# Retuned job schedule: parameter loads moved to the GpSimd DMA queue, row scaling moved to ScalarE, and one modulation GEMV deferred into the output projection

A Trainium2 kernel in Tile, reviewed for correctness before it was run.

## The reference

~~~python
import math
import jax, jax.numpy as jnp
from jax import lax
import numpy as np
D_MODEL = 2048
BATCH = 1
SEQ = 256
DEPTH = 1
N_MIXERS = 4
GROUP_WIDTH = D_MODEL // N_MIXERS
N_HEADS_GLA = 4
N_HEADS_GDN = 4
N_POOL_GROUPS = 4
N_HEADS_FOX = 4
HEAD_DIM = GROUP_WIDTH // 4
GLA_KEY_DIM = HEAD_DIM // 2
GLA_GATE_RANK = 16
GLA_GATE_TAU = 16.0
GDN_CONV = 4
POOL_WINDOWS = (2, 4, 8, 16)
POOL_GROUP_DIM = GROUP_WIDTH // N_POOL_GROUPS
CHUNK = 64
FOX_BLOCK = 128
D_FF = 256 * int(math.ceil(8 * D_MODEL / 3 / 256))
FFN_CONV = 3
EPS = 1e-6
IN_SPLITS = (
    N_HEADS_GLA * GLA_KEY_DIM,
    N_HEADS_GLA * GLA_KEY_DIM,
    GROUP_WIDTH,
    GROUP_WIDTH,
    GLA_GATE_RANK,
    3 * GROUP_WIDTH,
    GROUP_WIDTH,
    N_HEADS_GDN,
    N_HEADS_GDN,
    GROUP_WIDTH,
    GROUP_WIDTH,
    GROUP_WIDTH,
    GROUP_WIDTH,
    N_HEADS_FOX,
)
IN_WIDTH = sum(IN_SPLITS)
SPLIT_IDX = tuple(sum(IN_SPLITS[:i + 1]) for i in range(len(IN_SPLITS) - 1))
kernel_name = "hybrid_parallel_heads_block"
def rmsnorm(x, w):
    xf = x.astype(jnp.float32)
    y = xf * lax.rsqrt(jnp.mean(xf * xf, axis=-1, keepdims=True) + EPS)
    return (y * w.astype(jnp.float32)).astype(x.dtype)
def l2norm(x):
    return x * lax.rsqrt(jnp.sum(x * x, axis=-1, keepdims=True) + EPS)
def causal_dwconv(x, w):
    width, T = w.shape[0], x.shape[1]
    xp = jnp.pad(x, ((0, 0), (width - 1, 0), (0, 0)))
    return sum(xp[:, j:j + T] * w[j] for j in range(width))
def gla_mixer(q, k, v, g_out, g_lr, w_lr, b_lr, norm_w):
    B, T, _ = q.shape
    H, dk, dv, C = N_HEADS_GLA, GLA_KEY_DIM, HEAD_DIM, CHUNK
    N = T // C
    logg = jax.nn.log_sigmoid(g_lr @ w_lr + b_lr) / GLA_GATE_TAU
    to_c = lambda t, d: jnp.transpose(t.reshape(B, N, C, H, d), (1, 0, 3, 2, 4))
    qc, kc, vc = to_c(q * dk ** -0.5, dk), to_c(k, dk), to_c(v, dv)
    bcum = jnp.cumsum(to_c(logg, dk), axis=3)
    causal = jnp.tril(jnp.ones((C, C), bool))[:, :, None]
    def step(S, inp):
        qi, ki, vi, bi = inp
        diff = bi[:, :, :, None, :] - bi[:, :, None, :, :]
        decay = jnp.exp(jnp.where(causal, diff, -jnp.inf))
        att = jnp.einsum('bhtd,bhsd,bhtsd->bhts', qi, ki, decay)
        o = jnp.einsum('bhts,bhsv->bhtv', att, vi) + jnp.einsum('bhtd,bhdv->bhtv', qi * jnp.exp(bi), S)
        blast = bi[:, :, -1:, :]
        S = S * jnp.exp(blast)[:, :, 0, :, None] + jnp.einsum('bhsd,bhsv->bhdv', ki * jnp.exp(blast - bi), vi)
        return S, o
    S0 = jnp.zeros((B, H, dk, dv), jnp.float32)
    _, o = lax.scan(step, S0, (qc, kc, vc, bcum))
    o = jnp.transpose(o, (1, 0, 3, 2, 4)).reshape(B, T, H, dv)
    o = rmsnorm(o, norm_w) * jax.nn.silu(g_out.reshape(B, T, H, dv))
    return o.reshape(B, T, H * dv)
def gated_deltanet_mixer(qkv, g_out, beta_in, a_in, conv_w, a_log, dt_bias, norm_w):
    B, T, _ = qkv.shape
    H, d, C = N_HEADS_GDN, HEAD_DIM, CHUNK
    N = T // C
    qkv = jax.nn.silu(causal_dwconv(qkv, conv_w))
    q, k, v = jnp.split(qkv, 3, axis=-1)
    q = l2norm(q.reshape(B, T, H, d)) * d ** -0.5
    k = l2norm(k.reshape(B, T, H, d))
    v = v.reshape(B, T, H, d)
    beta = jax.nn.sigmoid(beta_in)
    g = -jnp.exp(a_log) * jax.nn.softplus(a_in + dt_bias)
    to_c = lambda t: jnp.moveaxis(t.reshape(B, N, C, H, -1), 3, 1)
    qc, kc, vc = to_c(q), to_c(k), to_c(v)
    bc = to_c(beta[..., None])
    gcum = jnp.cumsum(to_c(g[..., None])[..., 0], axis=-1)
    incl = jnp.tril(jnp.ones((C, C), bool))
    strict = jnp.tril(jnp.ones((C, C), bool), -1)
    decay = jnp.exp(jnp.where(incl, gcum[..., :, None] - gcum[..., None, :], -jnp.inf))
    kbeta = kc * bc
    lmat = jnp.where(strict, jnp.einsum('bhnid,bhnjd->bhnij', kbeta, kc) * decay, 0.0)
    rhs = jnp.concatenate([vc * bc, kbeta * jnp.exp(gcum)[..., None]], axis=-1)
    sol = lax.linalg.triangular_solve(lmat + jnp.eye(C, dtype=lmat.dtype), rhs,
                                      left_side=True, lower=True, unit_diagonal=True)
    u, w = sol[..., :d], sol[..., d:]
    attn = jnp.einsum('bhnid,bhnjd->bhnij', qc, kc) * decay
    def step(S, inp):
        q_i, k_i, u_i, w_i, a_i, g_i = inp
        v_new = u_i - jnp.einsum('bhck,bhkv->bhcv', w_i, S)
        o = (jnp.einsum('bhck,bhkv->bhcv', q_i * jnp.exp(g_i)[..., None], S)
             + jnp.einsum('bhij,bhjv->bhiv', a_i, v_new))
        g_last = g_i[..., -1:]
        S = S * jnp.exp(g_last)[..., None] + jnp.einsum(
            'bhck,bhcv->bhkv', k_i * jnp.exp(g_last - g_i)[..., None], v_new)
        return S, o
    xs = tuple(jnp.moveaxis(t, 2, 0) for t in (qc, kc, u, w, attn, gcum))
    S0 = jnp.zeros((B, H, d, d), jnp.float32)
    _, o = lax.scan(step, S0, xs)
    o = jnp.moveaxis(jnp.moveaxis(o, 0, 2), 1, 3).reshape(B, T, H, d)
    o = rmsnorm(o, norm_w) * jax.nn.silu(g_out.reshape(B, T, H, d))
    return o.reshape(B, T, H * d)
def pool_mixer(u, w_grp, scale):
    B, T, Cw = u.shape
    cs = jnp.pad(jnp.cumsum(u, axis=1), ((0, 0), (1, 0), (0, 0)))
    pos = jnp.arange(1, T + 1, dtype=jnp.float32)
    outs = []
    for gi, win in enumerate(POOL_WINDOWS):
        sl = slice(gi * POOL_GROUP_DIM, (gi + 1) * POOL_GROUP_DIM)
        csg = cs[:, :, sl]
        lower = jnp.pad(csg[:, :T - win + 1], ((0, 0), (win - 1, 0), (0, 0)))
        mean = (csg[:, 1:] - lower) / jnp.minimum(pos, float(win))[None, :, None]
        outs.append(mean - u[:, :, sl])
    dlt = jnp.stack(outs, axis=2)
    y = jnp.einsum('btgc,gcd->btgd', dlt, w_grp).reshape(B, T, Cw)
    return y * scale
def forgetting_attention(q, k, v, f_in, f_bias):
    B, T, _ = q.shape
    H, d = N_HEADS_FOX, HEAD_DIM
    heads = lambda t: jnp.moveaxis(t.reshape(B, T, H, d), 2, 1)
    q, k, v = heads(q) * d ** -0.5, heads(k), heads(v)
    F = jnp.cumsum(jnp.moveaxis(jax.nn.log_sigmoid(f_in + f_bias), 2, 1), axis=-1)
    outs = []
    for i in range(T // FOX_BLOCK):
        s0, e = i * FOX_BLOCK, (i + 1) * FOX_BLOCK
        logits = (jnp.einsum('bhqd,bhkd->bhqk', q[:, :, s0:e], k[:, :, :e])
                  + F[:, :, s0:e, None] - F[:, :, None, :e])
        mask = jnp.arange(s0, e)[:, None] >= jnp.arange(e)[None, :]
        p = jax.nn.softmax(jnp.where(mask, logits, -jnp.inf), axis=-1)
        outs.append(jnp.einsum('bhqk,bhkd->bhqd', p, v[:, :, :e]))
    o = jnp.concatenate(outs, axis=2)
    return jnp.moveaxis(o, 1, 2).reshape(B, T, H * d)
def conv_ffn(h, w_gate, w_up, conv_w, conv_b, w_down):
    gate = causal_dwconv(h @ w_gate, conv_w) + conv_b
    return (jax.nn.silu(gate) * (h @ w_up)) @ w_down
def setup_inputs(seed: int = 0) -> dict:
    key = jax.random.key(seed)
    ks = iter(jax.random.split(key, 32))
    nrm = lambda shape, s: jax.random.normal(next(ks), shape, jnp.float32) * s
    L, D, F = DEPTH, D_MODEL, D_FF
    x = nrm((BATCH, SEQ, D), 1.0)
    c = nrm((BATCH, D), 1.0)
    w_mod = nrm((L, D, 6 * D), 0.5 * D ** -0.5)
    b_mod = nrm((L, 6 * D), 0.02)
    norm_mix = 1.0 + nrm((L, D), 0.1)
    norm_ffn = 1.0 + nrm((L, D), 0.1)
    w_in = nrm((L, D, IN_WIDTH), D ** -0.5)
    gla_w_lr = nrm((L, GLA_GATE_RANK, N_HEADS_GLA * GLA_KEY_DIM), GLA_GATE_RANK ** -0.5)
    gla_b_lr = nrm((L, N_HEADS_GLA * GLA_KEY_DIM), 0.1)
    gla_norm = 1.0 + nrm((L, HEAD_DIM), 0.1)
    gdn_conv = nrm((L, GDN_CONV, 3 * GROUP_WIDTH), GDN_CONV ** -0.5)
    gdn_a_log = jnp.log(jax.random.uniform(next(ks), (L, N_HEADS_GDN), jnp.float32, 1.0, 16.0))
    dt = jnp.exp(jax.random.uniform(next(ks), (L, N_HEADS_GDN), jnp.float32, math.log(1e-3), math.log(1e-1)))
    gdn_dt_bias = dt + jnp.log(-jnp.expm1(-dt))
    gdn_norm = 1.0 + nrm((L, HEAD_DIM), 0.1)
    pool_w = nrm((L, N_POOL_GROUPS, POOL_GROUP_DIM, POOL_GROUP_DIM), POOL_GROUP_DIM ** -0.5)
    pool_scale = 1.0 + nrm((L, GROUP_WIDTH), 0.1)
    fox_f_bias = 2.0 + nrm((L, N_HEADS_FOX), 0.5)
    w_out = nrm((L, D, D), D ** -0.5)
    ffn_w_gate = nrm((L, D, F), D ** -0.5)
    ffn_w_up = nrm((L, D, F), D ** -0.5)
    ffn_conv_w = nrm((L, FFN_CONV, F), FFN_CONV ** -0.5)
    ffn_conv_b = nrm((L, F), 0.02)
    ffn_w_down = nrm((L, F, D), F ** -0.5)
    norm_final = 1.0 + nrm((D,), 0.1)
    return {"x": x, "c": c, "w_mod": w_mod, "b_mod": b_mod, "norm_mix": norm_mix, "norm_ffn": norm_ffn,
            "w_in": w_in, "gla_w_lr": gla_w_lr, "gla_b_lr": gla_b_lr, "gla_norm": gla_norm,
            "gdn_conv": gdn_conv, "gdn_a_log": gdn_a_log, "gdn_dt_bias": gdn_dt_bias, "gdn_norm": gdn_norm,
            "pool_w": pool_w, "pool_scale": pool_scale, "fox_f_bias": fox_f_bias, "w_out": w_out,
            "ffn_w_gate": ffn_w_gate, "ffn_w_up": ffn_w_up, "ffn_conv_w": ffn_conv_w,
            "ffn_conv_b": ffn_conv_b, "ffn_w_down": ffn_w_down, "norm_final": norm_final}
def reference(x, c, w_mod, b_mod, norm_mix, norm_ffn, w_in, gla_w_lr, gla_b_lr, gla_norm,
              gdn_conv, gdn_a_log, gdn_dt_bias, gdn_norm, pool_w, pool_scale, fox_f_bias, w_out,
              ffn_w_gate, ffn_w_up, ffn_conv_w, ffn_conv_b, ffn_w_down, norm_final):
    B, T, D = x.shape
    f32 = lambda t: t.astype(jnp.float32)
    cond = jax.nn.silu(c)
    for l in range(DEPTH):
        mod = (cond @ w_mod[l] + b_mod[l]).reshape(B, 6, D)
        sh1, sc1, g1, sh2, sc2, g2 = [mod[:, i, None, :] for i in range(6)]
        h = rmsnorm(x, norm_mix[l]) * (1.0 + sc1) + sh1
        proj = f32(h @ w_in[l])
        (gla_q, gla_k, gla_v, gla_g, gla_lr, gdn_qkv, gdn_g, gdn_b, gdn_a,
         pool_u, fox_q, fox_k, fox_v, fox_f) = jnp.split(proj, SPLIT_IDX, axis=-1)
        y_a = gla_mixer(gla_q, gla_k, gla_v, gla_g, gla_lr, f32(gla_w_lr[l]), f32(gla_b_lr[l]), gla_norm[l])
        y_b = gated_deltanet_mixer(gdn_qkv, gdn_g, gdn_b, gdn_a, f32(gdn_conv[l]), f32(gdn_a_log[l]),
                                   f32(gdn_dt_bias[l]), gdn_norm[l])
        y_c = pool_mixer(pool_u, f32(pool_w[l]), f32(pool_scale[l]))
        y_d = forgetting_attention(fox_q, fox_k, fox_v, fox_f, f32(fox_f_bias[l]))
        y = jnp.concatenate([y_a, y_b, y_c, y_d], axis=-1).astype(x.dtype) @ w_out[l]
        x = x + g1 * y
        h = rmsnorm(x, norm_ffn[l]) * (1.0 + sc2) + sh2
        x = x + g2 * conv_ffn(h, ffn_w_gate[l], ffn_w_up[l], ffn_conv_w[l], ffn_conv_b[l], ffn_w_down[l])
    return rmsnorm(x, norm_final)
_drawn_inputs = setup_inputs
def setup_inputs(seed=0):
    import zlib
    import numpy as np
    out = dict(_drawn_inputs(seed))
    spreads = {}
    factors = {'gla_w_lr': 3.698,
     'gla_b_lr': 8.0,
     'gla_norm': 5.074,
     'gdn_a_log': 7.095,
     'gdn_norm': 5.932,
     'pool_scale': 4.091,
     'fox_f_bias': 43.544,
     'ffn_conv_b': 8.0}
    for name, (base, spread) in spreads.items():
        noise = np.random.default_rng([zlib.crc32(name.encode()), seed]).standard_normal(out[name].shape)
        drawn = base * np.exp(spread * noise) if base else spread * noise
        out[name] = __import__('jax').numpy.asarray(drawn.astype(out[name].dtype))
    for name, factor in factors.items():
        out[name] = (out[name] * factor).astype(out[name].dtype)
    return out
~~~

## The kernel before

This version passed the check below.

Parts that the change does not touch are left out, as marked.

~~~python
from contextlib import ExitStack
import numpy as np
import concourse.bass as bass
import concourse.tile as tile
from concourse import mybir
from concourse._compat import with_exitstack
F32 = mybir.dt.float32
F32R = mybir.dt.float32r
U8 = mybir.dt.uint8
AF = mybir.ActivationFunctionType
ALU = mybir.AluOpType
AX = mybir.AxisListType
PSUM = bass.MemoryType.PSUM
P = 128
D = 2048
KT = D // P
T = 256
NT = T // P
FF = 5632
NF = FF // P
CH = 64
NC = T // CH
EPS = 1e-6
LEVELS = (1, 2, 4, 8, 16, 32)
C_GQ, C_GK, C_GV, C_GG, C_LR, C_QKV, C_DG = 0, 256, 512, 1024, 1536, 1552, 3088
C_B, C_PU, C_FQ, C_FK, C_FV, C_FF = 3600, 3608, 4120, 4632, 5144, 5656
K_ID = 0
K_INC = 128
K_SGT = K_INC + 128
K_LE = K_SGT + 128
K_ONE = K_LE + 128
K_GT = K_ONE + 128
K_NEG = K_GT + 128
K_INV = K_NEG + 128
K_LV = K_INV + 64
K_N = K_LV + 128
GROUPS = ((0, 4), (4, 4), (8, 4), (12, 4))
NG = len(GROUPS)
TAKE = (16, 12, 11)
ORDER = "gpfd"
ON_PE, PE_RATE = "s0 s1 h0", 0.38
ON_DVE, DVE_RATE = "h1 g0 g1", 0.69
def _consts():
    i = np.arange(P)
    s, t = i[:, None], i[None, :]
    same = (s // CH) == (t // CH)
    cols = [s == t, same & (s <= t), same & (s > t), s <= t, np.ones((P, P)), s > t]
    cols.append(np.where(t > s, -1e30, 0.0))
# ... lines 49 to 56 left out
def trunk_kernel(ctx: ExitStack, tc: tile.TileContext, x, c, w_mod, b_mod, norm_mix, norm_ffn, w_in,
                 gla_w_lr, gla_b_lr, gla_norm, gdn_conv, gdn_a_log, gdn_dt_bias, gdn_norm, pool_w,
                 pool_scale, fox_f_bias, w_out, ffn_w_gate, ffn_w_up, ffn_conv_w, ffn_conv_b, ffn_w_down,
                 norm_final, cst, out):
    nc = tc.nc
    V, S_, G, PE = nc.vector, nc.scalar, nc.gpsimd, nc.tensor
# ... lines 63 to 65 left out
    def rows(w):
        return w.rearrange("(k p) n -> p k n", p=P)
    wi_v, wm_v, wo_v, wg_v, wu_v, wd_v = rows(w_in), rows(w_mod), rows(w_out), rows(w_gate), rows(w_up), rows(w_down)
    keep = ctx.enter_context(tc.tile_pool(name="keep", bufs=1))
    wp = ctx.enter_context(tc.tile_pool(name="wp", bufs=3))
    def kt_(shape, name, dt=F32):
        return keep.tile(shape, dt, name=name, tag=name)
# ... lines 73 to 76 left out
    def stt(o, a, s, b, op0, op1):
        V.scalar_tensor_tensor(out=o, in0=a, scalar=s, in1=b, op0=op0, op1=op1)
    def tsc(o, a, s1, s2, op0, op1=None):
        if op1 is None:
            V.tensor_scalar(out=o, in0=a, scalar1=s1, scalar2=None, op0=op0)
        else:
            V.tensor_scalar(out=o, in0=a, scalar1=s1, scalar2=s2, op0=op0, op1=op1)
    def act(o, a, f, **kw):
        S_.activation(o, a, f, **kw)
    def split(hi, lo, src):
        S_.copy(hi, src)
        tt(lo, src, hi.bitcast(F32), ALU.subtract)
    def flat(ap):
        return ap.rearrange("p a b -> p (a b)")
    ident = kt_([P, P], "ident")
    nc.sync.dma_start(ident, cst[:, K_ID:K_ID + P])
    crow = kt_([KT, P], "crow")
    nc.sync.dma_start(crow, c[0].rearrange("(k p) -> k p", p=P))
    ones = kt_([P, P], "ones")
    V.memset(ones, 1.0)
# ... lines 97 to 101 left out
    V2 = kt_([P, 54], "V2")
    V3 = kt_([P, 3 * NF], "V3")
    CB = kt_([P, NF], "CB")
    cond = kt_([P, KT], "cond")
# ... lines 106 to 109 left out
    bigA = lambda: keep.tile([P, KT, 2 * T], F32R, name="bigA", tag="bigA")
    bigC = lambda: keep.tile([P, KT * T], F32, name="bigC", tag="bigC")
    bm = lambda i, k, n=1: V1[:, i * KT + k:i * KT + k + n]
    nmix, nffn = V1[:, 96:112], V1[:, 112:128]
    cw = lambda j, f: V2[:, j * 12 + f:j * 12 + f + 1]
    pscale, nw_gla, nw_gdn = V2[:, 48:52], V2[:, 52:53], V2[:, 53:54]
    def load(view, k0, nk, c0, n):
        wr = wp.tile([P, 1024], F32, name="wr", tag="wr", bufs=5).rearrange("p (k n) -> p k n", n=n)
        nc.sync.dma_start(wr[:, 0:nk], view[:, k0:k0 + nk, c0:c0 + n])
        return wr
    def load_split(view, k0, nk, c0, n):
        wr = load(view, k0, nk, c0, n)
        wh = wp.tile([P, 1024], F32R, name="wh", tag="wh", bufs=3).rearrange("p (k n) -> p k n", n=n)
        wl = wp.tile([P, 1024], F32R, name="wl", tag="wl", bufs=3).rearrange("p (k n) -> p k n", n=n)
# ... lines 124 to 131 left out
    def gemv(col0, done, pst=None, ready=lambda: True, bias=None):
        acc = pst() if pst else keep.tile([P, 1024], F32, name="ga", tag="ga")
# ... lines 134 to 136 left out
        for k in range(0, KT, 2):
            wms = []
            for kk in range(2):
                wms.append(wp.tile([P, 1024], F32, name="wm", tag="wm", bufs=4))
# ... lines 141 to 150 left out
            if k == KT - 2:
                while not ready():
                    yield
                with tc.high_priority():
                    if pst:
                        gr = wp.tile([P, 1024], F32, name="wr", tag="wr", bufs=5)[:, 0:512]
# ... lines 157 to 160 left out
            yield
    def to_row(dst, n0, pst):
        def f(parts):
            for j, (src, one) in enumerate(parts):
# ... lines 165 to 167 left out
        return f
    def to_col(dst, i, k0, nw, pst):
        def f(parts):
            b = pst()
# ... lines 172 to 179 left out
    with ExitStack() as ph:
        cp = ph.enter_context(tc.tile_pool(name="cp", bufs=1, reuse_waits="tile"))
        ct = cp.tile([P, K_N - P], F32, name="ct")
        mk = cp.tile([P, 2 * P * len(LEVELS)], U8, name="mk")
        K = lambda o, n=P: ct[:, o - P:o - P + n]
        up = [mk[:, P * i:P * i + P] for i in range(len(LEVELS))]
        lw = [mk[:, P * (i + len(LEVELS)):P * (i + len(LEVELS)) + P] for i in range(len(LEVELS))]
        smT = cp.tile([32, T], F32, name="smT")
        wlr = cp.tile([32, 256], F32, name="wlr")
        hrow = cp.tile([P, 12], F32, name="hrow")
        idr = cp.tile([P, P], F32R, name="idr")
        ngr = cp.tile([P, P], F32R, name="ngr")
        pr = cp.tile([P, 24, T], F32, name="pr")
        gv, fv = cp.tile([P, NT, 512], F32, name="gv"), cp.tile([P, NT, 512], F32, name="fv")
        exp_ = ph.enter_context(tc.tile_pool(name="exp", bufs=2, space=PSUM, reuse_waits="tile"))
        ext = lambda: exp_.tile([P, 512], F32, name="ext", tag="ext")
        HL = bigA()
        xnT = bigC().rearrange("p (k t) -> p k t", t=T)
        def ct_(name, shape):
            return cp.tile(shape, F32, name=name, tag=name)
        zz = [P, NT, 4]
        beta, g_, fl = ct_("beta", zz), ct_("g_", zz), ct_("fl", zz)
        def gates():
            b = ext()
            for t in range(NT):
                PE.transpose(b[:, t * 32:t * 32 + 32], smT[0:32, t * P:t * P + P], ident[0:32, 0:32])
# ... lines 206 to 209 left out
            S_.copy(z[:, :, 0:4], sm[:, :, 0:4])
            tt(z[:, :, 4:8], sm[:, :, 4:8], hrow[:, None, 4:8].broadcast_to(zz), ALU.add)
            stt(z[:, :, 8:12], sm[:, :, 8:12], -1.0, hrow[:, None, 8:12].broadcast_to(zz), ALU.mult, ALU.subtract)
            act(e, z, AF.Abs)
            act(e, e, AF.Exp, scale=-1.0)
            act(ea, hrow[:, 0:4], AF.Exp)
            tsc(d[:, :, 0:4], e[:, :, 0:4], 1.0, None, ALU.add)
            tsc(d[:, :, 4:12], e[:, :, 4:12], 2.0, None, ALU.add)
            V.reciprocal(out=d, in_=d)
            stt(beta, z[:, :, 0:4], 0.0, e[:, :, 0:4], ALU.is_ge, ALU.max)
            tt(beta, beta, d[:, :, 0:4], ALU.mult)
            tt(u, e[:, :, 4:12], d[:, :, 4:12], ALU.mult)
            tt(u2, u, u, ALU.mult)
            tsc(q, u2, 1.0 / 17, None, ALU.mult)
            for n in (15, 13, 11, 9, 7, 5, 3):
                stt(q, q, 1.0 / n, u2, ALU.add, ALU.mult)
            stt(q, q, 1.0, u, ALU.add, ALU.mult)
            tsc(q, q, 2.0, None, ALU.mult)
            stt(q, z[:, :, 4:12], 0.0, q, ALU.max, ALU.add)
            stt(g_, q[:, :, 0:4], -1.0, ea[:, None, :].broadcast_to(zz), ALU.mult, ALU.mult)
            tsc(fl, q[:, :, 4:8], -1.0, None, ALU.mult)
        with ExitStack() as st:
            sp = st.enter_context(tc.tile_pool(name="sp", bufs=1, reuse_waits="tile"))
            acp = st.enter_context(tc.tile_pool(name="acp", bufs=1, space=PSUM, reuse_waits="tile"))
            xt = sp.tile([P, NT, D], F32, name="xt")
            r1 = sp.tile([P, P], F32, name="r1")
            r2 = sp.tile([54, P], F32, name="r2")
            r3 = sp.tile([2 * NF, P], F32, name="r3")
            r4 = sp.tile([2 * NF, P], F32, name="r4")
            ssm = sp.tile([P, 4], F32, name="ssm")
            wsm = sp.tile([P, KT, 28], F32, name="wsm")
            wsh = sp.tile([P, KT, 28], F32R, name="wsh")
            wsl = sp.tile([P, KT, 28], F32R, name="wsl")
            for t in range(NT):
                nc.sync.dma_start(xt[:, t], x_v[:, t])
            nc.sync.dma_start(r1[0:96], b_mod[0].rearrange("(k p) -> k p", p=P))
            nc.sync.dma_start(r1[96:112], norm_mix[0].rearrange("(k p) -> k p", p=P))
            nc.sync.dma_start(r1[112:128], norm_ffn[0].rearrange("(k p) -> k p", p=P))
            V.memset(smT, 1.0)
            V.memset(wlr, 0.0)
            b = ext()
            PE.transpose(b[:, 0:KT], crow, ident[:KT, :KT])
            act(cond, b[:, 0:KT], AF.Silu)
            b = ext()
            PE.transpose(b[:, 0:P], r1, ident)
            S_.copy(V1, b[:, 0:P])
            tsc(V1[:, KT:2 * KT], V1[:, KT:2 * KT], 1.0, None, ALU.add)
            tsc(V1[:, 4 * KT:5 * KT], V1[:, 4 * KT:5 * KT], 1.0, None, ALU.add)
            for t in range(NT):
                act(flat(pr[:, 0:8]), xt[:, t], AF.Square, accum_out=ssm[:, t:t + 1])
            tsc(ssm[:, 2:4], ssm[:, 0:2], 1.0 / D, EPS, ALU.mult, ALU.add)
            G.tensor_tensor(out=ssm[:, 0:2], in0=ssm[:, 2:4], in1=mhalf[:, 0:2], op=ALU.pow)
            for t in range(NT):
                tsc(xt[:, t], xt[:, t], ssm[:, t:t + 1], None, ALU.mult)
            for k in range(0, KT, 2):
                b = ext().rearrange("p (k t) -> p k t", t=T)
                for kk in range(2):
                    for t in range(NT):
                        PE.transpose(b[:, kk, t * P:(t + 1) * P], xt[:, t, (k + kk) * P:(k + kk + 1) * P], ident)
                S_.copy(xnT[:, k:k + 2], b)
            acc = [acp.tile([P, 2, T], F32, name=f"acc{i}") for i in range(6)]
            for a in acc:
                V.memset(a, 0.0)
            def mods(g):
                for k0 in range(GROUPS[g][0], sum(GROUPS[g]), 4):
                    yield from mods4(k0, min(4, sum(GROUPS[g]) - k0))
            def mods4(k0, nk):
                n = nk * P
                def f(ga):
                    b = ext()
                    for i in range(2 * nk):
                        mm(b[:, i:i + 1], ga[:, i * P:i * P + P], ones[:, 0:1])
                    md = sp.tile([P, 2 * nk], F32, name="md", tag="md", bufs=2, padded_shape=[P, 16])
                    tt(md[:, 0:nk], b[:, 0:nk], bm(0, k0, nk), ALU.add)
                    tt(md[:, nk:], b[:, nk:2 * nk], bm(1, k0, nk), ALU.add)
                    tt(md[:, nk:], md[:, nk:], nmix[:, k0:k0 + nk], ALU.mult)
                    for kk in range(nk):
                        k = k0 + kk
                        h = sp.tile([P, T], F32, name="h", tag="h", bufs=2)
                        act(h, xnT[:, k], AF.Identity, scale=md[:, nk + kk:nk + kk + 1], bias=md[:, kk:kk + 1])
                        split(HL[:, k, 0:T], HL[:, k, T:], h)
                views = [wm_v[:, k, 0:2 * D].rearrange("p (s n) -> p s n", n=D)[:, :, P * k0:P * k0 + n]
                         for k in range(KT)]
                ga = keep.tile([P, 2 * n], F32, name="ga", tag="ga", padded_shape=[P, 1024])
                for k in range(KT):
                    wm = sp.tile([P, 2 * n], F32, name="wm", tag="wm", bufs=5, padded_shape=[P, 1024])
                    last_wm[0] = nc.sync.dma_start(wm.rearrange("p (s n) -> p s n", n=n), views[k])
                    accumulate(ga, wm, k)
                    if k == KT - 1:
                        with tc.high_priority():
                            f(ga)
                    yield
            def rest():
                nc.sync.dma_start(wlr[0:16], gla_w_lr[0])
                nc.sync.dma_start(wlr[28:29], gla_b_lr)
                nc.sync.dma_start(r2[0:48], gdn_conv[0].rearrange("j (k p) -> (j k) p", p=P))
                nc.sync.dma_start(r2[48:52], pool_scale[0].rearrange("(k p) -> k p", p=P))
                nc.sync.dma_start(r2[52:53], gla_norm)
                nc.sync.dma_start(r2[53:54], gdn_norm)
                nc.sync.dma_start(ct, cst[:, P:K_N])
                row = lambda ap: ap.partition_broadcast(P).rearrange("p o h -> p (o h)")
                nc.sync.dma_start(hrow[:, 0:4], row(gdn_a_log))
                nc.sync.dma_start(hrow[:, 4:8], row(gdn_dt_bias))
                nc.sync.dma_start(hrow[:, 8:12], row(fox_f_bias))
                nc.sync.dma_start(r3, ffn_conv_w[0, 0:2].rearrange("j (k p) -> (j k) p", p=P))
                nc.sync.dma_start(r4[0:NF], ffn_conv_w[0, 2].rearrange("(k p) -> k p", p=P))
                nc.sync.dma_start(r4[NF:], ffn_conv_b[0].rearrange("(k p) -> k p", p=P))
                b = ext()
                PE.transpose(b[:, 0:54], r2, ident[0:54, 0:54])
                S_.copy(V2, b[:, 0:54])
                b = ext()
                PE.transpose(b[:, 0:2 * NF], r3, ident[:2 * NF, :2 * NF])
                PE.transpose(b[:, 2 * NF:4 * NF], r4, ident[:2 * NF, :2 * NF])
                S_.copy(V3, b[:, 0:3 * NF])
                S_.copy(CB, b[:, 3 * NF:4 * NF])
                S_.copy(idr, ident)
                S_.copy(ngr, K(K_NEG))
                for i, m_ in enumerate(up + lw):
                    G.tensor_scalar(out=m_, in0=K(K_LV), scalar1=float(i + 1), scalar2=None, op0=ALU.is_equal)
            def small_load():
                nc.sync.dma_start(wsm[:, :, 0:16], wi_v[:, :, C_LR:C_LR + 16])
                nc.sync.dma_start(wsm[:, :, 16:24], wi_v[:, :, C_B:C_B + 8])
                nc.sync.dma_start(wsm[:, :, 24:28], wi_v[:, :, C_FF:C_FF + 4])
                split(wsh, wsl, wsm)
            def small():
                o = ext()[0:28, 0:T]
                for k in range(KT):
                    mm(o, wsh[:, k], HL[:, k, 0:T], start=k == 0, stop=False)
                    mm(o, wsh[:, k], HL[:, k, T:], start=False, stop=False)
                    mm(o, wsl[:, k], HL[:, k, 0:T], start=False, stop=k == KT - 1)
                S_.copy(smT[0:28], o)
            def gdn(g):
                k0, nk = GROUPS[g]
                for k2 in range(k0, k0 + nk, 2):
                    for c3 in range(3):
                        wh, wl = load_split(wi_v, k2, 2, C_QKV + 512 * c3, 512)
                        for kk in range(2):
                            k = k2 + kk
                            for f in range(4):
                                ft = c3 * 4 + f
                                o = acc[ft // 2][:, ft % 2]
                                fs = slice(f * P, f * P + P)
                                mm(o, wh[:, kk, fs], HL[:, k, 0:T], start=False, stop=False)
                                mm(o, wh[:, kk, fs], HL[:, k, T:], start=False, stop=False)
                                mm(o, wl[:, kk, fs], HL[:, k, 0:T], start=False, stop=k == KT - 1)
                        yield
            def add(dst, src, first, scale):
                if first:
                    if scale == 1.0:
                        S_.copy(dst, src)
                    else:
                        act(dst, src, AF.Copy, scale=scale)
                elif scale == 1.0:
                    tt(dst, src, dst, ALU.add)
                else:
                    stt(dst, src, scale, dst, ALU.mult, ALU.add)
            def pair(p, g0, g1):
                c0, tok, dst, scale = pairs[p]
                k0, k1 = GROUPS[g0][0], sum(GROUPS[g1 - 1])
                a = ext().rearrange("p (f t) -> p f t", t=T)
                for ka in range(k0, k1, 4):
                    kb = min(ka + 4, k1)
                    wh, wl = load_split(wi_v, ka, kb - ka, c0, 256)
                    for f in range(2):
                        for k in range(ka, kb):
                            fs = slice(f * P, f * P + P)
                            first, last = f == 0 and k == k0, k == k1 - 1
                            if tok:
                                xh, xl = HL[:, k, fs], HL[:, k, T + f * P:T + f * P + P]
                                three = ((xh, wh[:, k - ka]), (xh, wl[:, k - ka]), (xl, wh[:, k - ka]))
                            else:
                                xh, xl = HL[:, k, 0:T], HL[:, k, T:]
                                three = ((wh[:, k - ka, fs], xh), (wh[:, k - ka, fs], xl), (wl[:, k - ka, fs], xh))
                            for i, (l, r_) in enumerate(three):
                                mm(a[:, f], l, r_, start=first and i == 0, stop=last and i == 2)
                    yield
                with tc.high_priority():
                    add(dst, a, g0 == 0, scale)
            two = lambda c0, i0, sc=1.0: [(c0 + 256 * i, False, pr[:, i0 + 2 * i:i0 + 2 * i + 2], sc) for i in range(2)]
            tok = lambda c0, d: [(c0 + 256 * i, True, d[:, :, 256 * i:256 * i + 256], 1.0) for i in range(2)]
            kinds = {
                "g": [(C_GQ, False, pr[:, 0:2], CH ** -0.5), (C_GK, False, pr[:, 2:4], 1.0)] + tok(C_GV, gv) + two(C_GG, 4),
# ... lines 392 to 394 left out
            done = [0] * len(pairs)
            def extras(g):
                ps = range(len(pairs) - TAKE[g], len(pairs)) if g < NG - 1 else range(len(pairs))
                for p in ps:
                    yield from pair(p, done[p], g + 1)
                    done[p] = g + 1
            def jobs(seq, pst):
                col = pst or (ext)
                for job in seq.split():
                    kind, n = job[0], int(job[1])
                    k0, col0 = 8 * n, dict(s=4, h=3, g=2)[kind] * D + n * 1024
                    if kind == "s":
                        yield from gemv(col0, to_col(s2, 4, k0, nffn, col), pst)
                    elif kind == "h":
                        yield from gemv(col0, to_col(sh2, 3, k0, None, col), pst)
                    else:
                        yield from gemv(col0, g1_row(n, bgt), None,
                                        lambda: "gf"[n] in emitted and "s" in emitted, b_mod[:, col0:col0 + 1024])
            emitted = set()
            def marked(steps):
# ... lines 415 to 417 left out
            def g1_row(n, row):
                def f(parts):
                    name = ("gv", "fv")[n]
                    g1t[n] = cp.tile([P, 1024], F32, name=name, tag=name)
                    to_row(g1t[n], 0, row)(parts)
                return f
            bgt = lambda: bgp.tile([P, 512], F32, name="bgt", tag="bgt")
            bg = [marked(jobs(ON_PE, bgt)), jobs(ON_DVE, None)]
            for _ in mods(0):
                pass
            hold = [last_wm[0]]
            for g in range(NG):
                nxt = mods(g + 1) if g < NG - 1 else iter(())
                with tc.issue_after(hold[0].ins):
                    if g == NG - 1:
                        small()
                        gates()
                    for i, _ in enumerate(gdn(g)):
                        next(nxt, None)
                        if g == 0 and i == 2:
                            rest()
                            small_load()
                    if g == NG - 1:
                        break
                    for _ in extras(g):
                        next(nxt, None)
                for _ in nxt:
                    pass
                hold[0] = last_wm[0]
            qc = bigC()
            qkvT = qc[:, 0:12 * T].rearrange("p (f t) -> p f t", t=T)
            cvs = flat(xt).rearrange("p (f t) -> p f t", t=T)
            for b2 in (2, 3, 0, 1, 4, 5):
                S_.copy(qkvT[:, 2 * b2:2 * b2 + 2], acc[b2])
            for f0 in (4, 6, 0, 2, 8, 10):
                fts = (f0, f0 + 1)
                for ft in fts:
                    act(cvs[:, ft], qkvT[:, ft], AF.Copy, scale=cw(3, ft))
                for sh in (1, 2, 3):
                    for ft in fts:
# ... lines 458 to 460 left out
        bgp = ph.enter_context(tc.tile_pool(name="bgp", bufs=1, space=PSUM))
        oxp = ph.enter_context(tc.tile_pool(name="oxp", bufs=3, space=PSUM, reuse_waits="tile"))
        mx = ph.enter_context(ExitStack())
        gdp = mx.enter_context(tc.tile_pool(name="gdp", bufs=2, space=PSUM, reuse_waits="tile"))
        dp = mx.enter_context(tc.tile_pool(name="dp", bufs=1, reuse_waits="tile"))
        gdt = lambda: gdp.tile([P, 4, P], F32, name="gdt", tag="gdt")
        oxt = lambda: oxp.tile([P, 512], F32, name="oxt", tag="oxt")
        def dt_(name, shape):
            return dp.tile(shape, F32, name=name, tag=name)
        W4 = [P, 4, P]
        idb = ident[:, None, :].broadcast_to(W4)
        def big(name):
            return dp.tile([P, NT, 4, P], F32, name=name, tag=name)
        def part(i):
            return qc[:, i * 1024:i * 1024 + 1024].rearrange("p (t h n) -> p t h n", t=NT, h=4)
        def gated_deltanet():
            rqk = dt_("rqk", [P, NT, 8])
            b = flat(gdt())
            for ft in (4, 5, 6, 7, 0, 1, 2, 3):
                sq = dp.tile([P, T], F32, name="sq", tag="W", bufs=2, padded_shape=[P, 512])
                act(sq, qkvT[:, ft], AF.Square)
                for t in range(NT):
                    mm(b[:, t * 8 + ft:t * 8 + ft + 1], sq[:, t * P:t * P + P], ones[:, 0:1])
            tsc(rqk, b[:, 0:16].rearrange("p (t n) -> p t n", n=8), EPS, None, ALU.add)
            G.tensor_tensor(out=rqk, in0=rqk, in1=mhalf.rearrange("p (t n) -> p t n", n=8), op=ALU.pow)
            cq = dt_("cq", [P, NT, 4])
            tsc(cq, rqk[:, :, 0:4], P ** -0.5, None, ALU.mult)
            rk = rqk[:, :, 4:8]
            b = flat(gdt())
# ... lines 490 to 503 left out
            for t in range(NT):
                ts = slice(t * P, t * P + P)
                ag = dp.tile(W4, F32, name="ag", tag="W", bufs=2)
                for h in range(4):
                    act(ag[:, h], K(K_SGT), AF.Copy, scale=g_[:, t, h:h + 1])
                b = gdt()
                for h in range(4):
# ... lines 511 to 530 left out
            for li in range(1, len(LEVELS)):
                for t in range(NT):
                    W = dp.tile(W4, F32, name="W", tag="W", bufs=2)
# ... lines 534 to 604 left out
            for t in range(NT):
# ... lines 606 to 614 left out
                for h in range(4):
                    jk = dp.tile([P, P], F32, name="jk", tag="jk", bufs=2)
# ... lines 617 to 630 left out
        def gla(lp):
            lt = lambda shape, name, bufs=1, tag=None: lp.tile(shape, F32, name=name, tag=tag or name, bufs=bufs)
# ... lines 633 to 657 left out
            for li, m in enumerate(LEVELS):
# ... lines 659 to 661 left out
                E = lt(F2, "E", bufs=2)
# ... lines 663 to 732 left out
        def fox(fp):
            ft_ = lambda shape, name, bufs=1: fp.tile(shape, F32, name=name, tag=name, bufs=bufs)
            fq, fk = pr[:, 16:20], pr[:, 20:24]
            for h in range(4):
# ... lines 737 to 741 left out
                for t in range(NT):
# ... lines 743 to 755 left out
                    V.reciprocal(out=s4[:, 2:3], in_=s4[:, 1:2])
                    act(p[:, 0:n], p[:, 0:n], AF.Copy, scale=s4[:, 2:3])
                    for kk in range(t + 1):
                        PE.transpose(ptv[:, t + kk if kk == 0 else 2], p[:, kk * P:kk * P + P], ident)
                pt = ft_([P, 3, P], "pt", 2)
                S_.copy(pt, ptv)
                b = oxt()
                hs = slice(h * P, h * P + P)
                mm(b[:, 0:T], fv[:, 0, hs], flat(pt[:, 0:2]), stop=False)
                mm(b[:, P:T], fv[:, 1, hs], pt[:, 2], start=False)
                S_.copy(fq[:, h], b[:, 0:T])
        def pooling(pp):
            pw = pp.tile([P, 4, P], F32, name="pw")
            nc.sync.dma_start(pw, pool_w[0].rearrange("g c d -> c g d"))
            u = pr[:, 12:16]
            sa, sb = pp.tile([P, 4, T], F32, name="sa"), pp.tile([P, 4, T], F32, name="sb")
            cur, nxt = u, sa
            for li in range(4):
# ... lines 774 to 777 left out
                dl = pp.tile([P, T], F32, name="dl", tag="dl", bufs=2)
                hd = pp.tile([P, 16], F32, name="hd", tag="hd", bufs=2)
# ... lines 780 to 783 left out
                mm(b[:, 0:T], pw[:, li], dl)
                act(u[:, li], b[:, 0:T], AF.Copy, scale=pscale[:, li:li + 1])
                cur, nxt = nxt, (sb if nxt is sa else sa)
        ex = extras(NG - 1)
        rate, owed = (PE_RATE, DVE_RATE), [0.0, 0.0]
        def paced(steps):
            for _ in steps:
                for i in range(2):
                    owed[i] += rate[i]
                    while owed[i] >= 1:
                        owed[i] -= 1
                        with tc.issue_after(hold[0].ins):
                            next(bg[i], None)
                yield
        ex = paced(ex)
        on = gated_deltanet()
        upto = 0
        for o in ORDER:
            upto += len(kinds[o])
            while min(done[:upto]) < NG:
                next(ex, None)
            if o == "g":
                with tc.tile_pool(name="lp", bufs=1, reuse_waits="tile") as lp:
                    gla(lp)
            elif o == "f":
                with tc.tile_pool(name="fp", bufs=1, reuse_waits="tile") as fp:
# ... lines 810 to 814 left out
            else:
                with tc.tile_pool(name="pp", bufs=1, reuse_waits="tile") as pp:
                    pooling(pp)
            emitted.add(o)
        next(ex, None)
        with tc.issue_after(hold[0].ins):
            for b_ in bg:
                for _ in b_:
                    pass
        first = {"g": 0, "d": 4, "p": 8, "f": 12}
        order = [first[o] + i for o in ORDER for i in range(4)]
        chunks = ((0, 512), (512, 512), (1024, 512), (1536, 256), (1792, 256))
        Y2 = bigA()
        def project(n, a):
            c0, w = chunks[n]
            nk = 1024 // w
            for j in range(KT // nk):
                ks = order[nk * j:nk * j + nk]
                if n == 0:
                    for k in ks:
                        split(Y2[:, k, 0:T], Y2[:, k, T:], pr[:, k + 4])
                wh, wl = load_split(wo_v, ks[0], nk, c0, w)
                steps = [(kk, k, t) for kk, k in enumerate(ks) for t in range(NT)]
                if n == len(chunks) - 1 and ks[-1] == order[-1]:
                    steps.sort(key=lambda s: s[2])
                for kk, k, t in steps:
                    st, sp_ = j + kk == 0, nk * j + kk == KT - 1
                    xh, xl = Y2[:, k, t * P:t * P + P], Y2[:, k, T + t * P:T + t * P + P]
                    mm(a[t], xh, wh[:, kk], start=st, stop=False)
                    mm(a[t], xh, wl[:, kk], start=False, stop=False)
                    mm(a[t], xl, wh[:, kk], start=False, stop=sp_)
        sums = [[new() for _ in range(NT)] for new in (ext, oxt)]
        for n in range(2):
            project(n, sums[n])
        mx.close()
        wop = ph.enter_context(tc.tile_pool(name="wop", bufs=2, space=PSUM, reuse_waits="tile"))
        wot = lambda: wop.tile([P, 512], F32, name="wot", tag="wot")
        x1 = bigC().rearrange("p (t d) -> p t d", t=NT)
        for t in range(NT):
            nc.sync.dma_start(x1[:, t], x_v[:, t])
        x1s = kt_([P, NT, len(chunks)], "x1s")
        with tc.tile_pool(name="op", bufs=2, reuse_waits="tile") as op:
            for n, (c0, w) in enumerate(chunks):
                ns, gs = slice(c0, c0 + w), slice(c0 % 1024, c0 % 1024 + w)
                if n < 2:
                    a = sums[n]
                else:
                    a = [(wot, ext, oxt)[n - 2]()[:, 0:w] for _ in range(NT)]
                    project(n, a)
                for t in range(NT):
                    m_ = op.tile([P, 512], F32, name="m_", tag="m_")[:, 0:w]
                    tt(m_, a[t], g1t[c0 // 1024][:, gs], ALU.mult)
                    tt(x1[:, t, ns], x1[:, t, ns], m_, ALU.add)
                    act(m_, x1[:, t, ns], AF.Square, accum_out=x1s[:, t, n:n + 1])
    with ExitStack() as ph:
        fpp = ph.enter_context(tc.tile_pool(name="fpp", bufs=8, space=PSUM, reuse_waits="tile"))
        fpt = lambda: fpp.tile([P, 512], F32, name="fpt", tag="fpt")
        H2 = bigA()
        with tc.tile_pool(name="hp", bufs=2, reuse_waits="tile") as hp:
            s1 = hp.tile([P, 4], F32, name="s1", bufs=1)
            dg = hp.tile([P, NT, P], F32, name="dg", bufs=1)
            xT = hp.tile([P, KT, T], F32, name="xT", bufs=1)
            V.tensor_reduce(out=s1[:, 0:2], in_=x1s, axis=AX.X, op=ALU.add)
            tsc(s1[:, 2:4], s1[:, 0:2], 1.0 / D, EPS, ALU.mult, ALU.add)
            G.tensor_tensor(out=s1[:, 0:2], in0=s1[:, 2:4], in1=mhalf[:, 0:2], op=ALU.pow)
            for t in range(NT):
                tsc(dg[:, t], ident, s1[:, t:t + 1], None, ALU.mult)
            for k in range(0, KT, 2):
                b = fpt().rearrange("p (k t) -> p k t", t=T)
# ... lines 884 to 887 left out
            R = fpt()[:, 0:T]
            for t in range(NT):
                mm(R[:, t * P:t * P + P], ones, dg[:, t])
            for k in range(KT):
                h = hp.tile([P, T], F32, name="h2", tag="h2", bufs=2)
# ... lines 893 to 895 left out
        ap_ = ph.enter_context(tc.tile_pool(name="ap", bufs=1, reuse_waits="tile"))
        AH = ap_.tile([P, NF, T], F32R, name="AH")
        AL = ap_.tile([P, NF, T], F32R, name="AL")
        def proj(gp, view, c0):
            a = [fpt() for _ in range(4)]
            for g in range(KT // 2):
                wh, wl = load_split(view, 2 * g, 2, c0, 512)
                for kk in range(2):
                    k = 2 * g + kk
                    fs = lambda f: slice(f * P, f * P + P)
                    for f in range(4):
                        mm(a[f], wh[:, kk, fs(f)], H2[:, k], start=k == 0, stop=False)
                    for f in range(4):
                        mm(a[f][:, 0:T], wl[:, kk, fs(f)], H2[:, k, 0:T], start=False, stop=k == KT - 1)
            for b in a:
                lo = gp.tile([P, T], F32, name="lo", tag="lo")
# ... lines 912 to 914 left out
        with tc.tile_pool(name="gp", bufs=2, reuse_waits="tile") as gp:
            for n in range(NF // 4):
                gt = proj(gp, wg_v, 512 * n)
                ut = proj(gp, wu_v, 512 * n)
                for i in range(4):
                    f = 4 * n + i
                    w3 = lambda j: V3[:, j * NF + f:j * NF + f + 1]
                    cv = gp.tile([P, T], F32, name="cv2", tag="cv2")
                    act(cv, gt[i], AF.Identity, scale=w3(2), bias=CB[:, f:f + 1])
                    for sh in (1, 2):
                        stt(cv[:, sh:], gt[i][:, 0:T - sh], w3(2 - sh), cv[:, sh:], ALU.mult, ALU.add)
# ... lines 926 to 929 left out
        g2t, nft = Gt[:, 0:D], Gt[:, D:2 * D]
        held = [nc.sync.dma_start(nft, norm_final.partition_broadcast(P))]
        with tc.tile_pool(name="op2", bufs=1, reuse_waits="tile") as op:
            chunks = ((0, 512), (512, 512), (1024, 512), (1536, 512))
            fs = op.tile([P, NT, len(chunks) + 1], F32, name="fs")
            f1 = op.tile([P, 4], F32, name="f1")
            for n, (c0, w) in enumerate(chunks):
                ns = slice(c0, c0 + w)
                if c0 % 1024 == 0:
                    g2 = gemv(5 * D + c0, to_row(g2t, c0, fpt), bias=b_mod[:, 5 * D + c0:5 * D + c0 + 1024])
                a = [fpt()[:, 0:w] for _ in range(NT)]
                nk = 1024 // w
                held2 = []
                for g in range(NF // nk):
                    wh, wl = load_split(wd_v, nk * g, nk, c0, w)
                    steps = [(nk * g + kk, t, wh[:, kk], wl[:, kk]) for kk in range(nk) for t in range(NT)]
# ... lines 946 to 957 left out
                for t in range(NT):
                    ms = []
                    for i in range(m2):
                        hs = slice(i * w // m2, (i + 1) * w // m2)
                        cs = slice(c0 + hs.start, c0 + hs.stop)
                        m_ = op.tile([P, 512], F32, name="m2", tag="m2", bufs=2)[:, hs]
# ... lines 964 to 981 left out
_INS = ["x", "c", "w_mod", "b_mod", "norm_mix", "norm_ffn", "w_in", "gla_w_lr", "gla_b_lr", "gla_norm",
        "gdn_conv", "gdn_a_log", "gdn_dt_bias", "gdn_norm", "pool_w", "pool_scale", "fox_f_bias", "w_out",
        "ffn_w_gate", "ffn_w_up", "ffn_conv_w", "ffn_conv_b", "ffn_w_down", "norm_final"]
_OUTS = [((1, T, D), "float32")]
def kernel(**inputs):
# ... lines 987 to 993 left out
    for name in _INS + ["cst"]:
        a = host[name]
        arrays[f"in_{name}_dram"] = a
        args.append(nc.dram_tensor(f"in_{name}_dram", a.shape, mybir.dt.from_np(a.dtype), kind="ExternalInput").ap())
    for i, (shape, dtype) in enumerate(_OUTS):
        dt = mybir.dt.from_np(np.dtype(dtype))
        args.append(nc.dram_tensor(f"out_{i}_dram", shape, dt, kind="ExternalOutput").ap())
# ... lines 1001 to 1005 left out
~~~

## The change

The change aims to shorten the start and the middle of the kernel by taking small parameter loads off the sync queue and by starting more of the input-projection pairs early. The loads for `rest` and `small` go out from GpSimd, ordered behind a GpSimd multiply in the second modulation group. The transposes and masks that consume them move to the end of the third group. ScalarE now does the x row scaling in halves so that transposes can start sooner. The `h0` job leaves the TensorE background list and is spread over the `w_out` loads as a VectorE GEMV that finishes in the otherwise idle `bgt` bank.

~~~diff
--- before.py
+++ after.py
@@ -35,12 +35,13 @@
 K_LV = K_INV + 64
 K_N = K_LV + 128
 GROUPS = ((0, 4), (4, 4), (8, 4), (12, 4))
 NG = len(GROUPS)
-TAKE = (16, 12, 11)
+TAKE = (16, 14, 13)
 ORDER = "gpfd"
-ON_PE, PE_RATE = "s0 s1 h0", 0.38
-ON_DVE, DVE_RATE = "h1 g0 g1", 0.69
+ON_PE, PE_RATE = "s0 s1", 0.55
+ON_DVE, DVE_RATE = "h1 g0 g1", 0.79
+LATE, LATE_LOADS = "h0", 3
 def _consts():
     i = np.arange(P)
     s, t = i[:, None], i[None, :]
     same = (s // CH) == (t // CH)
@@ -258,10 +259,11 @@
             for t in range(NT):
                 act(flat(pr[:, 0:8]), xt[:, t], AF.Square, accum_out=ssm[:, t:t + 1])
             tsc(ssm[:, 2:4], ssm[:, 0:2], 1.0 / D, EPS, ALU.mult, ALU.add)
             G.tensor_tensor(out=ssm[:, 0:2], in0=ssm[:, 2:4], in1=mhalf[:, 0:2], op=ALU.pow)
-            for t in range(NT):
-                tsc(xt[:, t], xt[:, t], ssm[:, t:t + 1], None, ALU.mult)
+            for hs in (slice(0, D // 2), slice(D // 2, D)):
+                for t in range(NT):
+                    act(xt[:, t, hs], xt[:, t, hs], AF.Copy, scale=ssm[:, t:t + 1])
             for k in range(0, KT, 2):
                 b = ext().rearrange("p (k t) -> p k t", t=T)
                 for kk in range(2):
                     for t in range(NT):
@@ -272,8 +274,9 @@
                 V.memset(a, 0.0)
             def mods(g):
                 for k0 in range(GROUPS[g][0], sum(GROUPS[g]), 4):
                     yield from mods4(k0, min(4, sum(GROUPS[g]) - k0))
+            asked = [None]
             def mods4(k0, nk):
                 n = nk * P
                 def f(ga):
                     b = ext()
@@ -281,9 +284,12 @@
                         mm(b[:, i:i + 1], ga[:, i * P:i * P + P], ones[:, 0:1])
                     md = sp.tile([P, 2 * nk], F32, name="md", tag="md", bufs=2, padded_shape=[P, 16])
                     tt(md[:, 0:nk], b[:, 0:nk], bm(0, k0, nk), ALU.add)
                     tt(md[:, nk:], b[:, nk:2 * nk], bm(1, k0, nk), ALU.add)
-                    tt(md[:, nk:], md[:, nk:], nmix[:, k0:k0 + nk], ALU.mult)
+                    if k0 == GROUPS[1][0]:
+                        asked[0] = G.tensor_tensor(out=md[:, nk:], in0=md[:, nk:], in1=nmix[:, k0:k0 + nk], op=ALU.mult)
+                    else:
+                        tt(md[:, nk:], md[:, nk:], nmix[:, k0:k0 + nk], ALU.mult)
                     for kk in range(nk):
                         k = k0 + kk
                         h = sp.tile([P, T], F32, name="h", tag="h", bufs=2)
                         act(h, xnT[:, k], AF.Identity, scale=md[:, nk + kk:nk + kk + 1], bias=md[:, kk:kk + 1])
@@ -298,23 +304,24 @@
                     if k == KT - 1:
                         with tc.high_priority():
                             f(ga)
                     yield
+            def rest_load():
+                G.dma_start(wlr[0:16], gla_w_lr[0])
+                G.dma_start(wlr[28:29], gla_b_lr)
+                G.dma_start(r2[0:48], gdn_conv[0].rearrange("j (k p) -> (j k) p", p=P))
+                G.dma_start(r2[48:52], pool_scale[0].rearrange("(k p) -> k p", p=P))
+                G.dma_start(r2[52:53], gla_norm)
+                G.dma_start(r2[53:54], gdn_norm)
+                G.dma_start(ct, cst[:, P:K_N])
+                row = lambda ap: ap.partition_broadcast(P).rearrange("p o h -> p (o h)")
+                G.dma_start(hrow[:, 0:4], row(gdn_a_log))
+                G.dma_start(hrow[:, 4:8], row(gdn_dt_bias))
+                G.dma_start(hrow[:, 8:12], row(fox_f_bias))
+                G.dma_start(r3, ffn_conv_w[0, 0:2].rearrange("j (k p) -> (j k) p", p=P))
+                G.dma_start(r4[0:NF], ffn_conv_w[0, 2].rearrange("(k p) -> k p", p=P))
+                G.dma_start(r4[NF:], ffn_conv_b[0].rearrange("(k p) -> k p", p=P))
             def rest():
-                nc.sync.dma_start(wlr[0:16], gla_w_lr[0])
-                nc.sync.dma_start(wlr[28:29], gla_b_lr)
-                nc.sync.dma_start(r2[0:48], gdn_conv[0].rearrange("j (k p) -> (j k) p", p=P))
-                nc.sync.dma_start(r2[48:52], pool_scale[0].rearrange("(k p) -> k p", p=P))
-                nc.sync.dma_start(r2[52:53], gla_norm)
-                nc.sync.dma_start(r2[53:54], gdn_norm)
-                nc.sync.dma_start(ct, cst[:, P:K_N])
-                row = lambda ap: ap.partition_broadcast(P).rearrange("p o h -> p (o h)")
-                nc.sync.dma_start(hrow[:, 0:4], row(gdn_a_log))
-                nc.sync.dma_start(hrow[:, 4:8], row(gdn_dt_bias))
-                nc.sync.dma_start(hrow[:, 8:12], row(fox_f_bias))
-                nc.sync.dma_start(r3, ffn_conv_w[0, 0:2].rearrange("j (k p) -> (j k) p", p=P))
-                nc.sync.dma_start(r4[0:NF], ffn_conv_w[0, 2].rearrange("(k p) -> k p", p=P))
-                nc.sync.dma_start(r4[NF:], ffn_conv_b[0].rearrange("(k p) -> k p", p=P))
                 b = ext()
                 PE.transpose(b[:, 0:54], r2, ident[0:54, 0:54])
                 S_.copy(V2, b[:, 0:54])
                 b = ext()
@@ -326,13 +333,12 @@
                 S_.copy(ngr, K(K_NEG))
                 for i, m_ in enumerate(up + lw):
                     G.tensor_scalar(out=m_, in0=K(K_LV), scalar1=float(i + 1), scalar2=None, op0=ALU.is_equal)
             def small_load():
-                nc.sync.dma_start(wsm[:, :, 0:16], wi_v[:, :, C_LR:C_LR + 16])
-                nc.sync.dma_start(wsm[:, :, 16:24], wi_v[:, :, C_B:C_B + 8])
-                nc.sync.dma_start(wsm[:, :, 24:28], wi_v[:, :, C_FF:C_FF + 4])
+                for o, c, n in ((0, C_LR, 16), (16, C_B, 8), (24, C_FF, 4)):
+                    G.dma_start(wsm[:, :, o:o + n], wi_v[:, :, c:c + n])
+            def small():
                 split(wsh, wsl, wsm)
-            def small():
                 o = ext()[0:28, 0:T]
                 for k in range(KT):
                     mm(o, wsh[:, k], HL[:, k, 0:T], start=k == 0, stop=False)
                     mm(o, wsh[:, k], HL[:, k, T:], start=False, stop=False)
@@ -397,10 +403,10 @@
                 ps = range(len(pairs) - TAKE[g], len(pairs)) if g < NG - 1 else range(len(pairs))
                 for p in ps:
                     yield from pair(p, done[p], g + 1)
                     done[p] = g + 1
-            def jobs(seq, pst):
-                col = pst or (ext)
+            def jobs(seq, pst, col=None):
+                col = col or pst or ext
                 for job in seq.split():
                     kind, n = job[0], int(job[1])
                     k0, col0 = 8 * n, dict(s=4, h=3, g=2)[kind] * D + n * 1024
                     if kind == "s":
@@ -422,8 +428,9 @@
                     to_row(g1t[n], 0, row)(parts)
                 return f
             bgt = lambda: bgp.tile([P, 512], F32, name="bgt", tag="bgt")
             bg = [marked(jobs(ON_PE, bgt)), jobs(ON_DVE, None)]
+            late = jobs(LATE, None, bgt)
             for _ in mods(0):
                 pass
             hold = [last_wm[0]]
             for g in range(NG):
@@ -433,18 +440,21 @@
                         small()
                         gates()
                     for i, _ in enumerate(gdn(g)):
                         next(nxt, None)
-                        if g == 0 and i == 2:
-                            rest()
-                            small_load()
                     if g == NG - 1:
                         break
                     for _ in extras(g):
                         next(nxt, None)
                 for _ in nxt:
                     pass
                 hold[0] = last_wm[0]
+                if g == 0:
+                    with tc.issue_after(asked[0].ins):
+                        small_load()
+                        rest_load()
+                if g == 2:
+                    rest()
             qc = bigC()
             qkvT = qc[:, 0:12 * T].rearrange("p (f t) -> p f t", t=T)
             cvs = flat(xt).rearrange("p (f t) -> p f t", t=T)
             for b2 in (2, 3, 0, 1, 4, 5):
@@ -824,8 +834,9 @@
         first = {"g": 0, "d": 4, "p": 8, "f": 12}
         order = [first[o] + i for o in ORDER for i in range(4)]
         chunks = ((0, 512), (512, 512), (1024, 512), (1536, 256), (1792, 256))
         Y2 = bigA()
+        wo_loads = [0]
         def project(n, a):
             c0, w = chunks[n]
             nk = 1024 // w
             for j in range(KT // nk):
@@ -833,8 +844,11 @@
                 if n == 0:
                     for k in ks:
                         split(Y2[:, k, 0:T], Y2[:, k, T:], pr[:, k + 4])
                 wh, wl = load_split(wo_v, ks[0], nk, c0, w)
+                wo_loads[0] += 1
+                if n > 0 and wo_loads[0] % LATE_LOADS == 0:
+                    next(late, None)
                 steps = [(kk, k, t) for kk, k in enumerate(ks) for t in range(NT)]
                 if n == len(chunks) - 1 and ks[-1] == order[-1]:
                     steps.sort(key=lambda s: s[2])
                 for kk, k, t in steps:
@@ -865,8 +879,10 @@
                     m_ = op.tile([P, 512], F32, name="m_", tag="m_")[:, 0:w]
                     tt(m_, a[t], g1t[c0 // 1024][:, gs], ALU.mult)
                     tt(x1[:, t, ns], x1[:, t, ns], m_, ALU.add)
                     act(m_, x1[:, t, ns], AF.Square, accum_out=x1s[:, t, n:n + 1])
+        for _ in late:
+            pass
     with ExitStack() as ph:
         fpp = ph.enter_context(tc.tile_pool(name="fpp", bufs=8, space=PSUM, reuse_waits="tile"))
         fpt = lambda: fpp.tile([P, 512], F32, name="fpt", tag="fpt")
         H2 = bigA()
~~~

## The check

The check is the build for the chip, then a run in the instruction-level simulator with its race detector on. The run must end, and the outputs must be finite and agree with the reference within bounds. The ways it can end:

A. it passes
B. a data race: two accesses to the same memory (SBUF, PSUM or DRAM) that nothing orders, a PSUM bank conflict among them
C. a semaphore race: a wait that different increments can meet, or an increment or clear that is not ordered with a wait and can change what the wait sees
D. deadlock or hang: instructions wait on each other for ever, whether the build finds the cycle, the simulator stops, or the run times out
E. NaN or inf turns up in an output or on the way
F. wrong values: finite, but they differ from the reference by more than the check allows
G. a read of memory that was never written or still holds another tile's data, or an access out of bounds
H. the build refuses the kernel: no space, an operand or instruction that the hardware rules do not allow, or a check of the builder such as low-precision accumulation
I. the chip stops the program with an error

## The review, before the run

**GpSimd loads (least trusted place).** `rest_load` and `small_load` issue 16 DMAs under `tc.issue_after(asked[0].ins)`.
- `asked[0]` is set only where `k0 == GROUPS[1][0]`, that is 4. `mods(1)` runs `mods4(4, 4)`, and `for _ in nxt: pass` exhausts it before the `if g == 0` block, so `asked[0]` is never None there.
- The GpSimd multiply depends on `ga`, `b` and `md`, never on the 16 loads, so the new edge closes no cycle.
- No load casts or transposes. Every destination is F32 SBUF, and both multiply operands, `md` and `nmix`, are in SBUF.
- Descriptors: each `wsm` load has 128 × 16 = 2048 runs, about 129 per DMA engine, so the three make about 390. `ct` and the three `hrow` loads add about 8 per engine each, and the rest are small. The Trainium skill ("DMA: Bandwidth & Descriptors") puts each ring over 16 partitions of the carveout. At 16 KiB per partition and 16 B per descriptor that is roughly 1024 per engine, so it fits.
- The memset of `wlr` before its loads is an ordinary tracked write-after-write.

**Consumers moved later.** `rest()` now runs after group 2. Its products are `V2`, `V3`, `CB`, `idr`, `ngr` and the masks. `cw(3, ft)` and the mixers first use them after the group loop. `gates` needs `hrow`, loaded after group 0. `small()` now splits `wsm` itself. Columns 0:16, 16:24 and 24:28 cover all 28, so nothing unwritten is read.

**PSUM `ext`, two slots.** While a pair holds one, `mods4`'s `f` takes the second. `rest()` runs after `extras(2)` and `nxt` are exhausted, so no pair is open and its two tiles follow one another. In the last phase a pair and `h1`'s column tile make two, as before.

**TAKE.** There are 16 pairs. Pairs 0 and 1 stop after group 0, pair 2 after group 1, and the other 13 after group 2. `pair(p, done[p], g + 1)` starts at the recorded group, so none is skipped or repeated. The last pass has 2·3 + 2 + 13 = 21 steps. `mods` needs 16 steps and gets 6+16, 6+14 and 6+13.

**Background jobs.** 21 × 0.55 gives 11 of the 16 TensorE steps, and 21 × 0.79 gives 16 of the 24 VectorE steps. `g0` waits for `"s" in emitted`. The drain runs `bg[0]` first, so that condition becomes true and nothing spins.

**Late `h0`.** `project(0)` makes 8 loads. Counts divisible by 3 afterwards are 9, 12, 15, 18, 21, 24, 27 and 30, which is eight calls. `gemv` has eight yields, so its finish is emitted inside `project(4)`, and the loop after it ends the generator.
- `ga` has one slot. Its previous user `g1` was drained, and the next user is the final `gemv` in the FFN phase.
- `bgt` has one slot with no other user by then. `sums` and the later chunks hold `ext`, `oxt` and `wot`.
- Banks: 2+1+3+2 = 8 both before and after `mx.close()`.
- `bgp` is still open when `late` finishes, and `sh2` is written before the FFN phase reads it.
- `wm` keeps its four slots and drains through VectorE accumulation.

**ScalarE scaling.** `act(xt[:, t, hs], ..., AF.Copy, scale=ssm[:, t:t + 1])` has the form already used for `cvs`. Two halves × two rows cover all of `xt`. The in-place access is elementwise, and the transposes are ordered by tracked dependencies.

**Space and numerics.** No new SBUF tag appears. By estimate the setup phase stays near 202 KiB per partition, under the usable 208. `h0` only changes its fp32 summation order, so values should move at rounding level.

What remains doubtful is the new GpSimd queue traffic and its semaphores, and slot ordering under the new interleaving. Neither shows a concrete cycle or an unordered pair.

A 0.87, B 0.02, C 0.02, D 0.04, E 0.005, F 0.015, G 0.01, H 0.015, I 0.005

Forecast: A.

## The result

The version passed the check. It also gave the right result on a Trainium2 chip.

## Why

The printed evidence for the changed version is two passes: the check, and a right result on a Trainium2 chip. No earlier try and no run with a part left out is shown. The reasons below come from the code, and every "would have" is not run.

**Loads behind the GpSimd multiply.** `asked[0]` starts as None and is set when `f` is traced with `k0 == GROUPS[1][0]`, at the sixteenth step of `mods(1)`. The calls in `gdn(0)` and `extras(0)`, followed by `for _ in nxt: pass`, exhaust that generator before `with tc.issue_after(asked[0].ins):`. The edge points one way, because the multiply reads `md` and `nmix`. `nmix` is a slice of `V1`, which is filled from `r1` by sync loads that stayed in place. None of the 16 GpSimd loads feeds it.

Left at the old place, `g == 0 and i == 2`, the block would have met None, since only a few steps of `mods(1)` are traced by then. Had `nmix` come through one of the moved loads, the multiply would have been traced before that load and would have read unwritten memory.

**Loads and their readers.** `rest()` is traced after group 2 and `small()` at the start of group 3, both after the loads. Tile therefore sees ordinary read-after-write pairs on `r2`, `r3`, `r4`, `ct`, `hrow` and `wsm`. `V.memset(wlr, 0.0)` precedes the partial loads of `wlr`. The three `wsm` slices cover columns 0 to 27. Had `split(wsh, wsl, wsm)` been traced before the loads, it would have read unwritten memory.

**Pairs.** `TAKE = (16, 14, 13)` leaves pairs 0 and 1 at one group done, pair 2 at two and the other 13 at three. `pair(p, done[p], g + 1)` resumes from that record, so each pair sums all 16 k-tiles exactly once. A start computed from `g` alone would have skipped or repeated groups for pairs 0 to 2, giving wrong values.

**The deferred `h0`.** The counter reaches 9, 12, 15, 18, 21, 24, 27 and 30 after `project(0)`, which makes eight calls for the eight yields of `gemv`. The eighth call falls in `project(4)`, and the loop over `late` ends the generator inside the phase that owns `bgp`. `sh2` is thus traced before the FFN phase.

Its accumulator `ga` has one slot. In code order the previous holder is the drained `g1` and the next is the FFN `gemv`, so no holder waits on a later one. The finish uses `bgt`, because `col = col or pst or ext` takes the third argument. With that argument left out, it would have joined the `ext` rotation that the output sums use. Whether that only costs time is not run.

**PSUM.** `bgp`, `exp`, `oxp` and `gdp` hold 1 + 2 + 3 + 2 = 8 banks, and `wop` takes over the two that `gdp` gives up. In the group loop no pair is open when `rest()` takes its two `ext` tiles.

**Scaling on ScalarE.** Two halves over two rows cover `xt`, and the in-place access is elementwise. The transposes read what these calls write, so Tile orders them.

The evidence does not settle whether the new schedule is faster, how much room the space or the accuracy bound leaves, or what the left-out lines of `gemv`, `to_col` and `marked` contribute.

## On a chip

A simulator pass may leave open whether 16 more DMAs from GpSimd fit the software descriptor rings. The Trainium skill ("Debugging Trainium Hangs") lists too many descriptors on that queue as a cause of hangs. Here the chip run itself gave the right result, but it says nothing about repeated runs or other timing.

## The review in hindsight

The forecast was right. Three steps decided it. The review showed that `for _ in nxt: pass` forces `asked[0]` to be set before it is used, and that the multiply does not depend on the loads behind it. It listed the counts from 9 to 30 and matched them to the eight yields of `gemv`. It also followed the one `ga` slot and the one `bgt` slot from user to user.

It named the new GpSimd traffic as least trusted and put a number on it: about 390 descriptors per engine for `wsm`, against roughly 1024, a figure that takes each ring's 16 partitions as shared evenly among the 16 engines. That was the right place to spend arithmetic, since the move changes who builds the descriptors.

Two statements are thinner than the rest. That the drain makes `"s" in emitted` true rests on `marked`, whose body is left out. The figure of 202 KiB is given without its sum. Neither changes the outcome, since the build accepted the kernel and the run ended.

## What to carry to other kernels

When work is deferred into a later loop, count the resume calls against the generator's yields, and find the trip in which its finish is traced. Then check that its pools are still open there, and that each one-slot tag passes from a finished user to it and on to the next. When loads are held behind a chosen instruction, check that this instruction has been traced by then and needs none of those loads. When loads move to the GpSimd queue, check for DMA transposes, which that queue does not take, and count descriptors against the carveout, as the Trainium skill's DMA page allows.
